# Hybrid layer with retention, state-space branch, cross-attention and feed-forward

A Trainium2 kernel in raw Bass, and a series of changes to it. Each change is traced through the code, then its result is given.

The kernel streams weight chunks from DRAM through a ring of four `raw` slots. ScalarE copies each chunk into `w_hi`, VectorE subtracts to get `w_lo`, and the PE multiplies them in `gemm` into alternating halves of the four-bank `acc`. While the matmuls of one column group run, `slots` on ScalarE and VectorE and the hooks in `gemm` do the other work, such as retention heads, gating, the state-space groups, attention and normalisation, through `ptr` and `pss` in PSUM and shared regions of SBUF. Counting semaphores order the engines against one another. Within VectorE, where one operation reads what an earlier one wrote, `dve.drain()` or a wait on another engine's reply gives the order.

## The inputs

The reference program's inputs, by name, type and shape:

~~~text
x: float32 [1, 256, 2048]
mem: float32 [1, 256, 2048]
norm_mix_w: float32 [1, 2048]
w_in: float32 [1, 2048, 20544]
conv_w: float32 [1, 4, 6144]
conv_b: float32 [1, 6144]
dt_bias: float32 [1, 64]
a_log: float32 [1, 64]
d_skip: float32 [1, 64]
ret_norm_w: float32 [1, 2048]
ssd_norm_w: float32 [1, 4096]
w_ret_out: float32 [1, 2048, 2048]
w_ssd_out: float32 [1, 4096, 2048]
w_mix_out: float32 [1, 2048, 2048]
norm_xa_w: float32 [1, 2048]
mem_norm_w: float32 [1, 2048]
w_xq: float32 [1, 2048, 2048]
w_xkv: float32 [1, 2048, 4096]
w_xo: float32 [1, 2048, 2048]
norm_ff_w: float32 [1, 2048]
w_ff1: float32 [1, 2048, 8192]
w_ff2: float32 [1, 8192, 2048]
final_norm_w: float32 [2048]
~~~

## The kernel

This version passes the check below. Parts that the changes do not touch are left out, as marked.

~~~python
import math
from contextlib import ExitStack
import numpy as np
import concourse.bass as bass
from concourse import mybir
F32 = mybir.dt.float32
F32R = mybir.dt.float32r
ALU = mybir.AluOpType
ACT = mybir.ActivationFunctionType
AX = mybir.AxisListType
ds = bass.ds
P = 128
D = 2048
T = 256
NT = T // P
KT = D // P
EPS = 1e-6
HEADS, DK, DV = 8, 128, 256
INNER, SH, SP_, SG, SN = 4096, 64, 64, 8, 128
RH = SH // SG
CONV = INNER + 2 * SG * SN
XH, XD = 4, 512
FF = 8192
N = 512
CK = 2
RAW, RING, LEAD = 4, 4, 3
# ... lines 27 to 34 left out
V_MIX, V_XA, V_MEM, V_FF, V_RET, V_SSD, V_CB, V_CW = 0, 16, 32, 48, 64, 80, 112, 160
V_ALL = V_CW + 4 * (CONV // P)
C_ID, C_TRI, C_TGT, C_ONE, C_COS, C_SIN, C_ZETA, C_XI = 0, 128, 256, 384, 512, 640, 768, 776
C_ALL = 784
PHASES = [("qkv", 8, 8), ("gate", 4, 8), ("sig_a", 4, 8), ("ret_out", 4, 8), ("dt", 0, 8), ("bc", 4, 8),
          ("xz", 16, 8), ("sig_b", 4, 8), ("ssd_out", 4, 16), ("mix", 4, 8), ("xv", 4, 8), ("kq", 8, 8),
          ("xo", 4, 8), ("ff1a", 8, 8), ("ff2a", 4, 16), ("ff1b", 8, 8), ("ff2b", 4, 16)]
CHUNK, GROUP = {}, {}
# ... lines 43 to 47 left out
CPG = {n: s for n, _, s in PHASES}
COUNT = {n: k for n, k, _ in PHASES}
CHUNKS = _c
PACKS, SPLITS = {}, {}
_c = _g = 0
for _n, _k, _s in [("x", 8, 8), ("gate", 8, 8), ("bc", 8, 0), ("xz", 48, 16), ("ssd_out", 8, 8), ("mem", 8, 8),
                   ("mix", 8, 8), ("kq", 24, 8), ("xo", 8, 8), ("ff1a", 16, 16), ("ff1b", 16, 16)]:
    PACKS[_n], SPLITS[_n] = _c, _g
    _c += _k
    _g += _s
AT_RET, AT_SSD, AT_MEM, AT_XA, AT_FF, AT_HID, AT_X = 0, 0, 0, 16, 0, 16, 32
def hybrid_layer(nc, x, mem, w_in, conv_w, conv_b, dt_bias, a_log, d_skip, norm_mix_w, ret_norm_w, ssd_norm_w,
                 w_ret_out, w_ssd_out, w_mix_out, norm_xa_w, mem_norm_w, w_xq, w_xkv, w_xo, norm_ff_w, w_ff1,
                 w_ff2, final_norm_w, consts, decay, merged_dram, out):
    with ExitStack() as ctx:
        def sb(name, shape, dt=F32):
            return ctx.enter_context(nc.sbuf_tensor(name, shape, dt))
        def sem(name):
            return ctx.enter_context(nc.semaphore(name))
# ... lines 67 to 77 left out
        dstate = sb("dstate", [P, SH])
        small = sb("small", [P, 128])
        reg_a = sb("reg_a", [P, 4096])
        reg_b = sb("reg_b", [P, 4096])
# ... lines 82 to 85 left out
        acc = ctx.enter_context(nc.psum_tensor("acc", [P, 4 * N], F32))
        ptr = ctx.enter_context(nc.psum_tensor("ptr", [P, 2, N], F32))
        pss = ctx.enter_context(nc.psum_tensor("pss", [P, 2, N], F32))
        ident = cst[:, C_ID:C_ID + P]
        tri = cst[:, C_TRI:C_TRI + P]
        tri_gt = cst[:, C_TGT:C_TGT + P]
        ones = cst[:, C_ONE:C_ONE + P]
        cos = cst[:, C_COS:C_COS + P].rearrange("p (t a d) -> p t a d", t=NT, a=1)
        sin = cst[:, C_SIN:C_SIN + P].rearrange("p (t a d) -> p t a d", t=NT, a=1)
        ss_x, rs_x = small[:, 0:2], small[:, 2:4]
        ss_mem, rs_mem = small[:, 4:6], small[:, 6:8]
        ss_xa4, ss_xa, rs_xa = small[:, 8:16], small[:, 16:18], small[:, 18:20]
        ss_ff4, ss_ff, rs_ff = small[:, 20:28], small[:, 28:30], small[:, 30:32]
        ss_out, rs_out = small[:, 32:34], small[:, 34:36]
        ss_g, rs_g = small[:, 36:38], small[:, 38:40]
        mx, nmx, sm, rsm = small[:, 40:42], small[:, 42:44], small[:, 44:46], small[:, 46:48]
        bnst = small[:, 48:60].rearrange("p (t s) -> p t s", t=NT)
        bnag = small[:, 60:64]
        mv = small[:, 64:96]
        rgn = small[:, 96:112]
        dec_t = reg_c[:, 0:1024].rearrange("p (h i) -> p h i", h=HEADS)
        qkv = reg_c[:, 1024:2048].rearrange("p (t n) -> p t n", t=NT)
        rot_a = reg_c[:, 2048:2560].rearrange("p (t a d) -> p t a d", t=NT, a=4)
        rot_b = reg_c[:, 2560:3072].rearrange("p (t a d) -> p t a d", t=NT, a=4)
        rot = reg_c[:, 3072:3584].rearrange("p (t a d) -> p t a d", t=NT, a=4)
        rotm = reg_c[:, 3072:3584].rearrange("p (t a n) -> p t a n", t=NT, a=2)
        q_t, k_t = reg_c[:, 3584:3840], reg_c[:, 3840:4096]
        k_z = reg_a[:, 0:128]
        s_t = reg_a[:, 128:384].rearrange("p (c i) -> p c i", c=NT)
        kv_sb, cross_sb = reg_a[:, 384:640], reg_a[:, 640:896]
        y_ret = reg_b[:, :].rearrange("p (t n) -> p t n", t=NT)
        gated = reg_a[:, 0:1024].rearrange("p (t n) -> p t n", t=NT)
        sig_a = reg_c[:, :].rearrange("p (t n) -> p t n", t=NT)
        merged = sig_a
        bc_t = reg_a[:, :].rearrange("p (j n) -> p j n", j=16)
# ... lines 121 to 145 left out
        acc_read = sem("acc_read")
        tp_done = sem("tp_done")
        tp_hi = sem("tp_hi")
        tp_read = sem("tp_read")
# ... lines 150 to 157 left out
        rotated, kz_ready, qk_turned, qk_copied = (sem(n) for n in ("rotated", "kz_ready", "qk_turned", "qk_copied"))
        scores_done, decayed, kv_copied = (sem(n) for n in ("scores_done", "decayed", "kv_copied"))
        inner_done, cross_copied, y_stored = (sem(n) for n in ("inner_done", "cross_copied", "y_stored"))
        gated_ready = sem("gated_ready")
        dt_1, dt_2, dt_3, dt_4, dt_5 = (sem(f"dt_{j}") for j in range(1, 6))
# ... lines 163 to 167 left out
        dtri_ready, seg_done, exp_done, mt_ready = (sem(n) for n in ("dtri_ready", "seg_done", "exp_done", "mt_ready"))
        states_done, prev_ready, ydiag_done, yoff_done = (
            sem(n) for n in ("states_done", "prev_ready", "ydiag_done", "yoff_done"))
        y_added, y_gated, gss_done, gvar_done, gsqrt_done, grs_done, y_ready = (
            sem(n) for n in ("y_added", "y_gated", "gss_done", "gvar_done", "gsqrt_done", "grs_done", "y_ready"))
# ... lines 173 to 176 left out
        def need(eng, s, value):
            if isinstance(value, int) and value <= 0:
                return
            eng.wait_ge(s, value)
# ... lines 181 to 184 left out
        def acc_both(i):
            if isinstance(i, int):
                a = acc[:, (i % 2) * 2 * N:(i % 2 + 1) * 2 * N]
            else:
                a = acc[:, ds((i % 2) * (2 * N), 2 * N)]
            return a.rearrange("p (t n) -> p t n", t=NT)
        def group_end(phase, i):
            return CHUNK[phase] + CPG[phase] * (i + 1)
# ... lines 193 to 196 left out
        def tile_rows(w):
            return w.rearrange("(k p) n -> p k n", p=P)
        block = ctx.enter_context(nc.Block())
        @block.sync
        def _(sp):
# ... lines 202 to 250 left out
            with sp.Fori(0, 4) as i:
                plain("ssd_out", w_ssd_out[0], ds(i * N, N), i)
            with sp.Fori(0, 4) as i:
                plain("mix", w_mix_out[0], ds(i * N, N), i)
# ... lines 255 to 306 left out
        def _(pe):
            def turn(dst, src):
                return pe.transpose(dst, src, ident)
            def pack_start(m):
                need(pe, tp_read, m - 1)
            def split_pack(m, b, cols):
                pack_start(m)
                for k in range(2):
                    for t in range(NT):
                        last = turn(ptr[:, b, k * T + t * P:k * T + (t + 1) * P], cols(k, t))
                last.then_inc(tp_done, 1)
            def gemm(phase, i, at, hooks, parity=None, ready=None, lhs_at=0):
                par = i if parity is None else parity
                n0 = CHUNK[phase] + CPG[phase] * i
                need(pe, acc_read, GROUP[phase] + i - 1)
                for c in range(CPG[phase]):
# ... lines 323 to 336 left out
                    last.then_inc(w_used, 1)
                    for step in hooks.get(c, ()):
                        step()
            pe.wait_ge(in_cst, 16)
# ... lines 341 to 357 left out
            def ret_scores(i):
                pe.wait_ge(qk_copied, i + 1)
                pe.wait_ge(kz_ready, i + 1)
                need(pe, decayed, i)
                need(pe, kv_copied, i)
                for c in range(NT):
# ... lines 364 to 367 left out
            def ret_inner(i):
                pe.wait_ge(decayed, i + 1)
                pe.wait_ge(kv_copied, i + 1)
                need(pe, y_stored, i)
                for c in range(NT):
                    pe.matmul(ptr[:, 0, c * DV:(c + 1) * DV], s_t[:, c, :], qkv[:, c, 2 * DK:],
                              start=True, stop=True)
                pe.matmul(ptr[:, 1, 0:DV], q_t[:, P:2 * P], kv_sb, start=True, stop=True).then_inc(inner_done, 1)
            def retention(i):
                return {0: [lambda: qk_turn(i)], 2: [lambda: ret_scores(i)], 4: [lambda: ret_inner(i)]}
# ... lines 378 to 385 left out
            def gate(i):
                return {2: [lambda: gate_packs(i)]}
# ... lines 388 to 415 left out
            def nat_packs(m):
                for j in range(2):
                    split_pack(m + j, j, lambda k, t: nat[:, t, (2 * j + k) * P:(2 * j + k + 1) * P])
            def bc_turn(i):
                pe.wait_ge(acc_read, GROUP["bc"] + i + 1)
                nat_packs(PACKS["bc"] + 2 * i)
# ... lines 422 to 424 left out
            def xs_turn(g):
                pe.wait_ge(acc_read, GROUP["xz"] + 2 * g + 1)
                nat_packs(PACKS["xz"] + 6 * g)
            def xs_back(g):
                pe.wait_ge(xs_act, g + 1)
                for t in range(NT):
                    pack_start(PACKS["xz"] + 6 * g + 2 + t)
                    for q in range(4):
                        last = turn(ptr[:, t, q * P:(q + 1) * P], conv[:, q, t * P:(t + 1) * P])
                    last.then_inc(tp_done, 1)
            def ssd_cb(g):
                pe.wait_ge(bcg_ready, g + 1)
# ... lines 437 to 455 left out
            def ssd_diag(g, c):
# ... lines 457 to 461 left out
                for r in range(RH):
                    last = pe.matmul(ptr[:, 0, r * SP_:(r + 1) * SP_], e_m[c][:, r * P:(r + 1) * P],
                                     xdt[:, c, r * SP_:(r + 1) * SP_], start=True, stop=True)
                last.then_inc(ydiag_done, 1)
            def ssd_off(g):
                pe.wait_ge(prev_ready, g + 1)
                pe.matmul(ptr[:, 1, :], bcg[:, 1, P:2 * P], prev, start=True, stop=True).then_inc(yoff_done, 1)
# ... lines 469 to 473 left out
            def during_z(g):
                return {2: [lambda: xs_turn(g)], 6: [lambda: xs_back(g)]}
# ... lines 476 to 493 left out
            def merge_turn(i):
                pe.wait_ge(merged_ready, i + 1)
                nat_packs(PACKS["ssd_out"] + 2 * i)
            gemm("ssd_out", 0, AT_SSD, {}, ready={0: PACKS["xz"] + 48})
            with pe.Fori(1, 4) as i:
                gemm("ssd_out", i, AT_SSD, {2: [lambda: merge_turn(i - 1)]})
            def mem_packs(lo, hi):
                for m in range(lo, hi):
# ... lines 502 to 505 left out
            def h_turn(phase, base, i):
                pe.wait_ge(hg_ready, base + i + 1)
                nat_packs(PACKS[phase] + 2 * i)
            gemm("mix", 0, AT_X, {1: [lambda: merge_turn(3)], 5: [lambda: mem_packs(0, 2)],
                                  6: [lambda: mem_packs(2, 5)], 7: [lambda: mem_packs(5, 8)]},
                 ready={0: PACKS["ssd_out"] + 6, 6: PACKS["ssd_out"] + 8})
            with pe.Fori(1, 4) as i:
                gemm("mix", i, AT_X, {1: [lambda: h_turn("mix", 0, i - 1)]})
# ... lines 514 to 516 left out
            def k_turn(n):
                pe.wait_ge(acc_read, GROUP["kq"] + 2 * n + 1)
                nat_packs(PACKS["kq"] + 6 * n)
            def q_turn(n):
                pe.wait_ge(acc_read, GROUP["kq"] + 2 * n + 2)
                nat_packs(PACKS["kq"] + 6 * n + 2)
# ... lines 523 to 548 left out
            def attention(n):
                return {0: [lambda: q_turn(n)], 1: [lambda: x_scores(n)], 2: [lambda: p_turn(n)],
                        3: [lambda: p_v(n)], 4: [lambda: o_packs(n)]}
# ... lines 552 to 579 left out
        def _(act):
            def copy(o, i, scale=1.0):
                return act.activation(o, i, ACT.Copy, scale=scale)
            def split_hi(phase, i, c):
# ... lines 584 to 588 left out
                copy(w_hi[:, s, :], raw[:, s, :]).then_inc(hi_ready, 1)
            def slots(phase, i, hooks, final=False):
                for c in range(CPG[phase]):
                    if not (final and c + LEAD >= CPG[phase]):
                        split_hi(phase, i, c)
                    for step in hooks.get(c, ()):
                        step()
            def group_ready(phase, i):
                act.wait_ge(w_used, group_end(phase, i))
                need(act, acc_read, GROUP[phase] + i)
            def hi_pack(phase, m, b, at, col=None, sp_=None):
                act.wait_ge(tp_done, PACKS[phase] + m + 1)
                if col is None:
                    o = acts_hi[:, at:at + 2, :] if isinstance(at, int) else acts_hi[:, ds(at, 2), :]
# ... lines 603 to 622 left out
            def root(n, v):
                act.wait_ge(var_done, n)
                act.activation(v, v, ACT.Sqrt).then_inc(sqrt_done, 1)
            def qkv_copy(i):
                group_ready("qkv", i)
                need(act, inner_done, i)
                need(act, rotated, i)
                if isinstance(i, int) and i == 0:
                    act.wait_ge(rs_done, 1)
                for t in range(NT):
                    last = copy(qkv[:, t, :], acc_of(i, t), rs_x[:, t:t + 1])
                last.then_inc(acc_read, 1)
            def qk_copy(i):
                act.wait_ge(qk_turned, i + 1)
                copy(q_t, pss[:, 0, 0:T], DK ** -0.5)
                copy(k_t, pss[:, 0, T:2 * T]).then_inc(qk_copied, 1)
            def kv_copy(i):
                act.wait_ge(scores_done, i + 1)
                act.wait_ge(decayed, i + 1)
                copy(kv_sb, pss[:, 1, T:T + DV]).then_inc(kv_copied, 1)
            def cross_copy(i):
                act.wait_ge(inner_done, i + 1)
                need(act, y_stored, i)
                xi = cst[:, C_XI + i:C_XI + i + 1] if isinstance(i, int) else cst[:, ds(i + C_XI, 1)]
                copy(cross_sb, ptr[:, 1, 0:DV], xi).then_inc(cross_copied, 1)
            def retention(i):
                return {0: [lambda: qkv_copy(i)], 1: [lambda: qk_copy(i)], 3: [lambda: kv_copy(i)],
                        5: [lambda: cross_copy(i)]}
            slots("qkv", 0, {0: [lambda: root(1, rs_x)]})
            with act.Fori(1, HEADS) as i:
                slots("qkv", i, retention(i - 1))
            def gate_silu(i):
                group_ready("gate", i)
                need(act, tp_done, PACKS["gate"] + 2 * i)
                for t in range(NT):
                    last = act.activation(gated[:, t, :], acc_of(i, t), ACT.Silu, scale=rs_x[:, t:t + 1])
                last.then_inc(acc_read, 1)
            def gate_hi(i):
                for j in range(2):
                    hi_pack("gate", 2 * i + j, j, 4 * i + (AT_RET + 2 * j), 4 * i + (V_RET + 2 * j))
            def gate(i):
                return {0: [lambda: gate_silu(i)], 3: [lambda: gate_hi(i)]}
# ... lines 665 to 685 left out
            def dt_ln():
                act.wait_ge(dt_3, 1)
                act.activation(wk[:, 3], wk[:, 2], ACT.Ln).then_inc(dt_4, 1)
# ... lines 689 to 692 left out
            def ds_exp_():
                act.wait_ge(ds_ready, 1)
                act.activation(dstate[:, :], dstate[:, :], ACT.Exp).then_inc(ds_exp, 1)
            def nat_copy(phase, i, m, scale, parity=None):
                group_ready(phase, i)
                need(act, tp_done, m)
                for t in range(NT):
                    last = copy(nat[:, t, :], acc_of(i if parity is None else parity, t), scale[:, t:t + 1])
# ... lines 701 to 705 left out
            def bc(i):
                return {0: [lambda: nat_copy("bc", i, PACKS["bc"] + 2 * i, rs_x)], 6: [lambda: bc_silu(i)]}
# ... lines 708 to 717 left out
            def xs_silu(g):
                act.wait_ge(xconv_done, 2 * g + 2)
                act.activation(conv, conv, ACT.Silu).then_inc(xs_act, 1)
            def xs_nat(g):
                need(act, xdt_ready, g)
                for t in range(NT):
                    act.wait_ge(tp_done, PACKS["xz"] + 6 * g + 3 + t)
                    copy(xs_n[:, t, :], ptr[:, t, :]).then_inc(tp_read, 1)
            def z_silu(g):
                group_ready("xz", 2 * g + 1)
                need(act, y_gated, g)
                for t in range(NT):
                    last = act.activation(s_z[:, t, :], acc_of(1, t), ACT.Silu, scale=rs_x[:, t:t + 1])
                last.then_inc(acc_read, 1)
            def bn_copy(g):
                act.wait_ge(cb_done, g + 1)
                need(act, states_done, g)
                copy(bn_sb, ptr[:, 0, 0:P]).then_inc(bn_ready, 1)
            def seg_exp(g, c):
                act.wait_ge(seg_done, 2 * g + c + 1)
                need(act, ydiag_done, 2 * g)
                act.activation(e_m[c].rearrange("p (h n) -> p h n", h=2), pss[:, :, :], ACT.Exp) \
                    .then_inc(exp_done, 1)
            def prev_copy(g):
                act.wait_ge(states_done, g + 1)
                copy(prev, ptr[:, 1, :]).then_inc(prev_ready, 1)
            def y_squares(g):
                act.wait_ge(y_gated, g + 1)
                for t in range(NT):
                    last = act.activation(junk[:, :], y_ssd[:, t, :], ACT.Square, accum_out=ss_g[:, t:t + 1])
                    act.drain() if t == 0 else None
                last.then_inc(gss_done, 1)
            def y_scale(g):
                act.wait_ge(gvar_done, g + 1)
                act.activation(rs_g, rs_g, ACT.Sqrt).then_inc(gsqrt_done, 1)
                act.wait_ge(grs_done, g + 1)
                for t in range(NT):
                    last = copy(y_ssd[:, t, :], y_ssd[:, t, :], rs_g[:, t:t + 1])
                last.then_inc(y_ready, 1)
            def ssd_hi(g):
                for j in range(2):
                    hi_pack("xz", 6 * g + 4 + j, j, 4 * g + (AT_SSD + 2 * j), 4 * g + (V_SSD + 2 * j))
            def during_z(g):
                return {1: [lambda: xs_copy(g)], 5: [lambda: xs_silu(g)], 7: [lambda: xs_nat(g)]}
# ... lines 762 to 777 left out
            def sig_b_first():
                act.wait_ge(tp_done, PACKS["xz"] + 48)
                sig_to("sig_b", 0, sig_b)
            slots("sig_b", 1, {1: [sig_b_first]})
            with act.Fori(2, 4) as i:
                slots("sig_b", i, {1: [lambda: sig_to("sig_b", i - 1, sig_b)]})
            def merge_hi(i):
                for j in range(2):
                    hi_pack("ssd_out", 2 * i + j, j, 4 * i + (AT_X + 2 * j))
            slots("ssd_out", 0, {1: [lambda: sig_to("sig_b", 3, sig_b)]})
            with act.Fori(1, 4) as i:
                slots("ssd_out", i, {3: [lambda: merge_hi(i - 1)]})
            def mem_squares():
                act.wait_ge(in_mem, 16)
# ... lines 792 to 797 left out
            def mem_hi(lo, hi):
                for m in range(lo, hi):
                    hi_pack("mem", m, m % 2, AT_MEM + 2 * m, V_MEM + 2 * m)
# ... lines 801 to 809 left out
            def h_hi(phase, i, at, col):
                for j in range(2):
                    hi_pack(phase, 2 * i + j, j, 4 * i + (at + 2 * j), 4 * i + (col + 2 * j))
            def mix(i):
                return {0: [lambda: h_save(0, i, ss_xa4)], 2: [lambda: h_hi("mix", i, AT_XA, V_XA)]}
# ... lines 815 to 832 left out
            def k_copy(n):
                m = PACKS["mix"] + 8 if isinstance(n, int) and n == 0 else n * 6 + (PACKS["kq"] - 2)
                nat_copy("kq", 2 * n, m, rs_mem, parity=0)
            def turned(m, n, dst, prior=None):
                for j in range(2):
                    act.wait_ge(tp_done, PACKS["kq"] + 6 * n + m + j + 1)
                    copy(dst[:, 2 * j:2 * j + 2, :], ptr[:, j, :].rearrange("p (k n) -> p k n", k=2)) \
                        .then_inc(tp_read, 1)
            def k_turned(n):
                need(act, xscores_done, n)
                turned(0, n, kx_t)
            def q_copy(n):
                nat_copy("kq", 2 * n + 1, PACKS["kq"] + 6 * n + 2, rs_xa, parity=1)
            def q_turned(n):
                turned(2, n, qx_t)
# ... lines 848 to 854 left out
            def p_copy(n):
                act.wait_ge(pt_done, n + 1)
                copy(prob_t, pss[:, 1, :]).then_inc(pt_copied, 1)
            def o_hi(n):
                for j in range(2):
                    hi_pack("kq", 6 * n + 4 + j, j, 4 * n + (AT_X + 2 * j))
# ... lines 861 to 868 left out
            def xo(i):
                return {0: [lambda: h_save(4, i, ss_ff4)], 2: [lambda: h_hi("xo", i, AT_FF, V_FF)]}
# ... lines 871 to 885 left out
            def up(phase, i):
                return {0: [lambda: relu(phase, i)], 2: [lambda: sq_hi(phase, i)]}
# ... lines 888 to 904 left out
                last = act.activation(reg_c[:, D:2 * D], hres[:, t, :], ACT.Square, accum_out=ss_out[:, t:t + 1])
                act.drain() if t == 0 else None
            last.then_inc(ss_done, 1)
            root(6, rs_out)
        @block.vector
        def _(dve):
            def tt(o, a, b, op):
                return dve.tensor_tensor(o, a, b, op)
            def split_lo(phase, i, c):
                n = CHUNK[phase] + CPG[phase] * i + c + LEAD
                s = (c + LEAD) % RAW
                dve.wait_ge(hi_ready, n + 1)
                tt(w_lo[:, s, :], raw[:, s, :], w_hi[:, s, :].bitcast(F32), ALU.subtract).then_inc(lo_ready, 1)
            def slots(phase, i, hooks, final=False):
                for c in range(CPG[phase]):
                    if not (final and c + LEAD >= CPG[phase]):
                        split_lo(phase, i, c)
                    if c in hooks:
                        dve.drain()
                    for step in hooks.get(c, ()):
                        step()
            def group_ready(phase, i):
                dve.wait_ge(w_used, group_end(phase, i))
                need(dve, acc_read, GROUP[phase] + i)
            def lo_pack(split, m, b, at, col=None):
                dve.wait_ge(tp_hi, SPLITS[split] + m + 1)
                if col is None:
                    a = slice(at, at + 2) if isinstance(at, int) else ds(at, 2)
                    tt(acts_lo[:, a, :], ptr[:, b, :].rearrange("p (k n) -> p k n", k=2),
                       acts_hi[:, a, :].bitcast(F32), ALU.subtract).then_inc(tp_read, 1)
                    return
                for k in range(2):
                    a, v = at + k, col + k
                    if isinstance(a, int):
                        lo, hi = acts_lo[:, a, :], acts_hi[:, a, :]
                    else:
                        lo = acts_lo[:, ds(a, 1), :].rearrange("p a n -> p (a n)")
                        hi = acts_hi[:, ds(a, 1), :].rearrange("p a n -> p (a n)")
                    sc = vec[:, v:v + 1] if isinstance(v, int) else vec[:, ds(v, 1)]
                    last = dve.scalar_tensor_tensor(lo, ptr[:, b, k * T:(k + 1) * T], sc, hi.bitcast(F32),
                                                    ALU.mult, ALU.subtract)
                last.then_inc(tp_read, 1)
            def mean_square(ss, out_, width):
                return dve.tensor_scalar(out_, ss, 1.0 / width, EPS, ALU.mult, ALU.add)
            def rstd(n, v):
                dve.wait_ge(sqrt_done, n)
                dve.reciprocal(v, v).then_inc(rs_done, 1)
                dve.drain()
            dve.wait_ge(vec_turned, 1)
            dve.tensor_copy(vec[:, :], pss[:, 0, 0:V_ALL]).then_inc(vec_ready, 1)
            for n in range(LEAD):
                dve.wait_ge(hi_ready, n + 1)
                tt(w_lo[:, n, :], raw[:, n, :], w_hi[:, n, :].bitcast(F32), ALU.subtract).then_inc(lo_ready, 1)
            dve.drain()
            for m in range(8):
                lo_pack("x", m, m % 2, AT_X + 2 * m, V_MIX + 2 * m)
            dve.wait_ge(ss_done, 1)
            mean_square(ss_x, rs_x, D).then_inc(var_done, 1)
            def rotate(i):
                dve.wait_ge(acc_read, GROUP["qkv"] + i + 1)
                need(dve, qk_turned, i)
                need(dve, scores_done, i)
                qk = qkv[:, :, 0:2 * DK].rearrange("p t (a d) -> p t a d", a=4)
                tt(rot_a, qk, cos.broadcast_to([P, NT, 4, DK // 2]), ALU.mult)
                tt(rot_b, qk, sin.broadcast_to([P, NT, 4, DK // 2]), ALU.mult)
                dve.drain()
                a2 = rot_a.rearrange("p t (a h) d -> p (t a) h d", h=2)
                b2 = rot_b.rearrange("p t (a h) d -> p (t a) h d", h=2)
                r2 = rot.rearrange("p t (a h) d -> p (t a) h d", h=2)
                tt(r2[:, :, 0, :], a2[:, :, 0, :], b2[:, :, 1, :], ALU.subtract)
                tt(r2[:, :, 1, :], a2[:, :, 1, :], b2[:, :, 0, :], ALU.add).then_inc(rotated, 1)
                dve.drain()
                z = cst[:, C_ZETA + i:C_ZETA + i + 1] if isinstance(i, int) else cst[:, ds(i + C_ZETA, 1)]
                dve.tensor_scalar(k_z, rotm[:, 0, 1, :], z, None, ALU.mult).then_inc(kz_ready, 1)
            def decay_scores(i):
                dve.wait_ge(scores_done, i + 1)
                need(dve, inner_done, i)
                d = dec_t[:, i:i + 1, :] if isinstance(i, int) else dec_t[:, ds(i, 1), :]
                tt(s_t, pss[:, 1, 0:T].rearrange("p (c n) -> p c n", c=NT), d.broadcast_to([P, NT, P]), ALU.mult) \
                    .then_inc(decayed, 1)
            def ret_y(i):
                dve.wait_ge(inner_done, i + 1)
                cols = slice(i * DV, (i + 1) * DV) if isinstance(i, int) else ds(i * DV, DV)
                dve.tensor_copy(y_ret[:, 0, cols], ptr[:, 0, 0:DV])
                dve.wait_ge(cross_copied, i + 1)
                tt(y_ret[:, 1, cols], ptr[:, 0, DV:2 * DV], cross_sb, ALU.add)
                dve.drain()
                for t in range(NT):
                    dve.bn_stats(bnst[:, t, :], y_ret[:, t, cols])
                dve.drain()
                for t in range(NT):
                    dve.bn_aggr(bnag[:, 2 * t:2 * t + 2], bnst[:, t, :])
                dve.drain()
                m = mv[:, 4 * i:4 * i + 4] if isinstance(i, int) else mv[:, ds(i * 4, 4)]
                dve.tensor_copy(m, bnag).then_inc(y_stored, 1)
                dve.drain()
            def retention(i):
                return {0: [lambda: rotate(i)], 3: [lambda: decay_scores(i)], 5: [lambda: ret_y(i)]}
            slots("qkv", 0, {1: [lambda: rstd(1, rs_x), lambda: dve.wait_ge(in_dec, 16)]})
            with dve.Fori(1, HEADS) as i:
                slots("qkv", i, retention(i - 1))
            def head_vars():
                v = mv.rearrange("p (j s) -> p j s", s=2)[:, :, 1]
                dve.tensor_scalar(rgn, v, EPS, None, ALU.add).then_inc(var_done, 1)
            def gate_mul(i):
                for t in range(NT):
                    for h in range(2):
                        if isinstance(i, int):
                            y = y_ret[:, t, i * N + h * DV:i * N + (h + 1) * DV]
                            j = 4 * i + 2 * h + t
                            mu, r = mv[:, 2 * j:2 * j + 1], rgn[:, j:j + 1]
                        else:
                            y = y_ret[:, t, ds(i * N + h * DV, DV)]
                            mu, r = mv[:, ds(i * 8 + (4 * h + 2 * t), 1)], rgn[:, ds(i * 4 + (2 * h + t), 1)]
                        dve.tensor_scalar(y, y, mu, r, ALU.subtract, ALU.mult)
                dve.drain()
# ... lines 1021 to 1026 left out
            def gate(i):
                return {0: [lambda: gate_mul(i)], 3: [lambda: gate_lo(i)]}
# ... lines 1029 to 1096 left out
            def bc_conv(i):
                need(dve, bc_ready, i)
                for j in range(2):
                    dve.wait_ge(tp_done, PACKS["bc"] + 2 * i + j + 1)
                    conv_pack(j, 2 * j, i * 4 + (INNER // P + 2 * j)).then_inc(tp_read, 1)
                dve.drain()
# ... lines 1103 to 1109 left out
            def xs_conv(g, j):
                if j == 0:
                    need(dve, yoff_done, g)
                dve.wait_ge(tp_done, PACKS["xz"] + 6 * g + j + 1)
                conv_pack(j, 2 * j, g * 4 + 2 * j).then_inc(tp_read, 1)
                dve.drain()
                dve.nop().then_inc(xconv_done, 1)
            def heads3(ap):
                return ap.rearrange("p (r d) -> p r d", r=RH)
            def xdt_mul(g):
                dve.wait_ge(tp_read, PACKS["xz"] + 6 * g + 4)
                need(dve, ydiag_done, 2 * g)
                for t in range(NT):
                    tt(heads3(xdt[:, t, :]), heads3(xs_n[:, t, :]), by_head(dtt[:, t, :], g, SP_), ALU.mult)
                need(dve, tp_done, PACKS["xz"] + 6 * g)
                for t in range(NT):
                    tt(heads3(y_ssd[:, t, :]), heads3(xs_n[:, t, :]), by_head(headrow[:, 2, :], g, SP_), ALU.mult)
# ... lines 1127 to 1136 left out
                dve.wait_ge(bn_ready, g + 1)
                tt(cbm, ptr[:, 0, P:3 * P].rearrange("p (c l) -> p c l", c=NT),
                   tri.rearrange("p (a l) -> p a l", a=1).broadcast_to([P, NT, P]), ALU.mult) \
                    .then_inc(cbm_ready, 1)
            def decay_cb(g, c):
                dve.wait_ge(exp_done, 2 * g + c + 1)
                e3 = e_m[c].rearrange("p (r l) -> p r l", r=RH)
                tt(e3, e3, cbm[:, c:c + 1, :].broadcast_to([P, RH, P]), ALU.mult).then_inc(mt_ready, 1)
            def add_y0(g):
                dve.wait_ge(ydiag_done, 2 * g + 1)
                tt(y_ssd[:, 0, :], ptr[:, 0, :], y_ssd[:, 0, :], ALU.add).then_inc(y_added, 1)
            def add_off(g):
                dve.wait_ge(yoff_done, g + 1)
                tt(heads3(junk[:, :]), heads3(ptr[:, 1, :]), by_head(eacs[:, :], g, SP_), ALU.mult)
                dve.drain()
                tt(y_ssd[:, 1, :], junk[:, :], y_ssd[:, 1, :], ALU.add).then_inc(y_added, 1)
            def add_y1(g):
                dve.drain()
                dve.wait_ge(ydiag_done, 2 * g + 2)
                tt(y_ssd[:, 1, :], ptr[:, 0, :], y_ssd[:, 1, :], ALU.add).then_inc(y_added, 1)
                dve.drain()
                dve.wait_ge(acc_read, GROUP["xz"] + 2 * g + 2)
                tt(y_ssd, y_ssd, s_z, ALU.mult).then_inc(y_gated, 1)
            def y_rstd(g):
                dve.wait_ge(gss_done, g + 1)
                mean_square(ss_g, rs_g, N).then_inc(gvar_done, 1)
                dve.wait_ge(gsqrt_done, g + 1)
                dve.reciprocal(rs_g, rs_g).then_inc(grs_done, 1)
            def ssd_lo(g):
                for j in range(2):
                    lo_pack("xz", 2 * g + j, j, 4 * g + (AT_SSD + 2 * j), 4 * g + (V_SSD + 2 * j))
            def during_z(g):
                return {3: [lambda: xs_conv(g, 0)], 4: [lambda: xs_conv(g, 1)], 7: [lambda: xdt_mul(g)]}
            def during_xs(g):
                return {0: [lambda: tri_da(g, 0), lambda: mask_cb(g)], 1: [lambda: tri_da(g, 1)],
                        2: [lambda: decay_cb(g, 0)], 4: [lambda: decay_cb(g, 1), lambda: add_y0(g)],
# ... lines 1173 to 1177 left out
                        out_.setdefault(c, []).extend(steps)
                return out_
            def before_ssd():
                dve.wait_ge(ds_exp, 1)
                dve.wait_ge(m_stored, 16)
            slots("xz", 0, {3: [lambda: bc_conv(3), before_ssd]})
            slots("xz", 1, during_z(0))
            with dve.Fori(1, SG) as g:
                slots("xz", g * 2, during_xs(g - 1))
                slots("xz", g * 2 + 1, join({0: [lambda: ssd_lo(g - 1)]}, during_z(g)))
            slots("sig_b", 0, join(during_xs(SG - 1), {7: [lambda: ssd_lo(SG - 1)]}))
            with dve.Fori(1, 4) as i:
                slots("sig_b", i, {})
            def merge(i):
                group_ready("ssd_out", i)
                cols = slice(i * N, (i + 1) * N) if isinstance(i, int) else ds(i * N, N)
                tt(sig_b[:, :, cols], acc_both(i), sig_b[:, :, cols], ALU.mult).then_inc(acc_read, 1)
                dve.drain()
                need(dve, tp_done, PACKS["ssd_out"] + 2 * i)
                tt(nat[:, :, :], sig_b[:, :, cols], merged[:, :, cols], ALU.add).then_inc(merged_ready, 1)
            def merge_lo(i):
                for j in range(2):
                    lo_pack("ssd_out", 2 * i + j, j, 4 * i + (AT_X + 2 * j))
            slots("ssd_out", 0, {5: [lambda: dve.wait_ge(in_m, 16)]})
            with dve.Fori(1, 4) as i:
                slots("ssd_out", i, {1: [lambda: merge(i - 1)], 3: [lambda: merge_lo(i - 1)]})
            def mem_lo(lo, hi):
                for m in range(lo, hi):
                    lo_pack("mem", m, m % 2, AT_MEM + 2 * m, V_MEM + 2 * m)
            def sum4(ss4, pattern, out_, width):
                dve.tensor_reduce(out_, ss4.rearrange(pattern, t=NT), axis=AX.X, op=ALU.add)
                dve.drain()
                mean_square(out_, out_, width).then_inc(var_done, 1)
            def mem_var():
                dve.wait_ge(ss_done, 2)
                sum4(ss_ff4, "p (t j) -> p t j", rs_mem, D)
            def h_add(phase, base, i, m):
                group_ready(phase, i)
                need(dve, tp_done, m)
                need(dve, h_saved, base + i)
                cols = slice(i * N, (i + 1) * N) if isinstance(i, int) else ds(i * N, N)
# ... lines 1219 to 1222 left out
            def mix_add(i):
                first = isinstance(i, int) and i == 0
                h_add("mix", 0, i, PACKS["ssd_out"] + 8 if first else PACKS["mix"] + 2 * i)
                dve.drain()
                dve.nop().then_inc(hg_ready, 1)
# ... lines 1228 to 1230 left out
            def mix(i):
                return {0: [lambda: mix_add(i)], 2: [lambda: h_lo("mix", i, AT_XA, V_XA)]}
            with dve.Fori(1, 4) as i:
                slots("mix", i, mix(i - 1))
            def xa_var():
                dve.wait_ge(h_saved, 4)
                sum4(ss_xa4, "p (j t) -> p t j", rs_xa, D)
            slots("xv", 0, {**mix(3), 4: [xa_var], 6: [lambda: rstd(4, rs_xa)]})
            with dve.Fori(1, 4) as i:
                slots("xv", i, {})
            def softmax_max(n):
                dve.wait_ge(xscores_done, n + 1)
                dve.reduce_max(mx, pss[:, 0, :].rearrange("p (t m) -> p t m", t=NT), AX.X)
                dve.drain()
                dve.tensor_scalar(nmx, mx, -(XD ** -0.5), None, ALU.mult).then_inc(nmx_ready, 1)
            def o_scale(n):
                dve.wait_ge(prob_ready, n + 1)
                dve.reciprocal(rsm, sm)
                dve.drain()
                dve.wait_ge(pv_done, n + 1)
                need(dve, tp_done, PACKS["kq"] + 6 * n)
                for t in range(NT):
                    last = dve.tensor_scalar(o_n[:, t, :], pss[:, t, :], rsm[:, t:t + 1], None, ALU.mult)
                last.then_inc(o_ready, 1)
            def o_lo(n):
                for j in range(2):
                    lo_pack("kq", 2 * n + j, j, 4 * n + (AT_X + 2 * j))
            def attention(n):
                return {1: [lambda: softmax_max(n)], 3: [lambda: o_scale(n)], 5: [lambda: o_lo(n)]}
            slots("kq", 0, {})
            slots("kq", 1, {})
            with dve.Fori(1, XH) as n:
                slots("kq", n * 2, attention(n - 1))
                slots("kq", n * 2 + 1, {})
            slots("xo", 0, attention(XH - 1))
            def xo_add(i):
                first = isinstance(i, int) and i == 0
                h_add("xo", 4, i, PACKS["kq"] + 24 if first else PACKS["xo"] + 2 * i)
                dve.drain()
                dve.nop().then_inc(hg_ready, 1)
            def xo(i):
                return {0: [lambda: xo_add(i)], 2: [lambda: h_lo("xo", i, AT_FF, V_FF)]}
# ... lines 1273 to 1277 left out
            def square(phase, i):
                dve.wait_ge(acc_read, GROUP[phase] + i + 1)
                need(dve, tp_done, (PACKS["xo"] + 8 if isinstance(i, int) and i == 0 and phase == "ff1a"
                                    else PACKS[phase] + 2 * i))
                tt(sq_n, nat[:, :, :], nat[:, :, :], ALU.mult).then_inc(sq_ready, 1)
# ... lines 1283 to 1285 left out
            def up(phase, i):
                return {0: [lambda: square(phase, i)], 2: [lambda: sq_lo(phase, i)]}
# ... lines 1288 to 1291 left out
            slots("ff1a", 0, {**xo(3), 4: [ff_var], 6: [lambda: rstd(5, rs_ff)]})
            with dve.Fori(1, 8) as i:
                slots("ff1a", i, up("ff1a", i - 1))
            slots("ff2a", 0, up("ff1a", 7))
            with dve.Fori(1, 4) as i:
                slots("ff2a", i, {1: [lambda: down_add("ff2a", i - 1)]})
            slots("ff1b", 0, {1: [lambda: down_add("ff2a", 3)]})
            with dve.Fori(1, 8) as i:
                slots("ff1b", i, up("ff1b", i - 1))
            slots("ff2b", 0, up("ff1b", 7))
            with dve.Fori(1, 3) as i:
                slots("ff2b", i, {1: [lambda: down_add("ff2b", i - 1)]})
            slots("ff2b", 3, {1: [lambda: down_add("ff2b", 2)]}, final=True)
            down_add("ff2b", 3)
            dve.wait_ge(ss_done, 3)
            mean_square(ss_out, rs_out, D).then_inc(var_done, 1)
            rstd(6, rs_out)
            dve.wait_ge(in_fn, 16)
            for t in range(NT):
                dve.scalar_tensor_tensor(hres[:, t, :], hres[:, t, :], rs_out[:, t:t + 1], fnw,
                                         ALU.mult, ALU.mult).then_inc(h_done, 1)
def constants():
    f = np.float32
    c = np.zeros((P, C_ALL), f)
    i = np.arange(P)
    c[:, C_ID:C_ID + P] = np.eye(P, dtype=f)
    c[:, C_TRI:C_TRI + P] = i[:, None] <= i[None, :]
    c[:, C_TGT:C_TGT + P] = i[:, None] > i[None, :]
    c[:, C_ONE:C_ONE + P] = 1.0
    half = DK // 2
    inv = np.exp(f(-math.log(10000.0)) * np.arange(half, dtype=f) / f(half)).astype(f)
    ang = (np.arange(T, dtype=f)[:, None] * inv[None, :]).astype(f)
    for at, fn in ((C_COS, np.cos), (C_SIN, np.sin)):
        c[:, at:at + P] = fn(ang.astype(np.float64)).astype(f).reshape(NT, P, half).transpose(1, 0, 2).reshape(P, P)
    log_g = np.log(f(1.0) - np.exp2(f(-5.0) - np.arange(HEADS, dtype=f))).astype(f)
# ... lines 1327 to 1332 left out
_INS = ['x', 'mem', 'w_in', 'conv_w', 'conv_b', 'dt_bias', 'a_log', 'd_skip', 'norm_mix_w', 'ret_norm_w',
        'ssd_norm_w', 'w_ret_out', 'w_ssd_out', 'w_mix_out', 'norm_xa_w', 'mem_norm_w', 'w_xq', 'w_xkv', 'w_xo',
        'norm_ff_w', 'w_ff1', 'w_ff2', 'final_norm_w']
def kernel(**inputs):
# ... lines 1337 to 1340 left out
    def give(name, a):
        arrays[f"in_{name}"] = a
        args[name] = nc.dram_tensor(f"in_{name}", a.shape, mybir.dt.from_np(a.dtype), kind="ExternalInput").ap()
# ... lines 1344 to 1348 left out
    args["merged_dram"] = nc.dram_tensor("merged_dram", (P, NT * D), F32, kind="Internal").ap()
    args["out"] = nc.dram_tensor("out_0", (1, T, D), F32, kind="ExternalOutput").ap()
# ... lines 1351 to 1354 left out
~~~

## The check

Each version is built for the chip and then run in the instruction-level simulator with its race detector on. The run must end, and the outputs must be finite and agree with the reference within bounds. A version can fail by a data race (a PSUM bank conflict among them), a semaphore race, a deadlock, NaN or inf, wrong values, a read of memory that it has not written, or a refusal by the build. The simulator fills memory that was never written with NaN and refuses most reads of bytes that still belong to an earlier tile.

## Change 1, to the kernel above

~~~diff
--- before.py
+++ after.py
@@ -100,7 +100,6 @@
         ss_g, rs_g = small[:, 36:38], small[:, 38:40]
         mx, nmx, sm, rsm = small[:, 40:42], small[:, 42:44], small[:, 44:46], small[:, 46:48]
         bnst = small[:, 48:60].rearrange("p (t s) -> p t s", t=NT)
-        bnag = small[:, 60:64]
         mv = small[:, 64:96]
         rgn = small[:, 96:112]
         dec_t = reg_c[:, 0:1024].rearrange("p (h i) -> p h i", h=HEADS)
@@ -949,7 +948,6 @@
             def rstd(n, v):
                 dve.wait_ge(sqrt_done, n)
                 dve.reciprocal(v, v).then_inc(rs_done, 1)
-                dve.drain()
             dve.wait_ge(vec_turned, 1)
             dve.tensor_copy(vec[:, :], pss[:, 0, 0:V_ALL]).then_inc(vec_ready, 1)
             for n in range(LEAD):
@@ -993,10 +991,9 @@
                     dve.bn_stats(bnst[:, t, :], y_ret[:, t, cols])
                 dve.drain()
                 for t in range(NT):
-                    dve.bn_aggr(bnag[:, 2 * t:2 * t + 2], bnst[:, t, :])
-                dve.drain()
-                m = mv[:, 4 * i:4 * i + 4] if isinstance(i, int) else mv[:, ds(i * 4, 4)]
-                dve.tensor_copy(m, bnag).then_inc(y_stored, 1)
+                    m = mv[:, 4 * i + 2 * t:4 * i + 2 * t + 2] if isinstance(i, int) else mv[:, ds(i * 4 + 2 * t, 2)]
+                    last = dve.bn_aggr(m, bnst[:, t, :])
+                last.then_inc(y_stored, 1)
                 dve.drain()
             def retention(i):
                 return {0: [lambda: rotate(i)], 3: [lambda: decay_scores(i)], 5: [lambda: ret_y(i)]}
@@ -1151,8 +1148,8 @@
                 dve.drain()
                 tt(y_ssd[:, 1, :], junk[:, :], y_ssd[:, 1, :], ALU.add).then_inc(y_added, 1)
             def add_y1(g):
-                dve.drain()
                 dve.wait_ge(ydiag_done, 2 * g + 2)
+                dve.drain()
                 tt(y_ssd[:, 1, :], ptr[:, 0, :], y_ssd[:, 1, :], ALU.add).then_inc(y_added, 1)
                 dve.drain()
                 dve.wait_ge(acc_read, GROUP["xz"] + 2 * g + 2)
@@ -1192,8 +1189,8 @@
                 group_ready("ssd_out", i)
                 cols = slice(i * N, (i + 1) * N) if isinstance(i, int) else ds(i * N, N)
                 tt(sig_b[:, :, cols], acc_both(i), sig_b[:, :, cols], ALU.mult).then_inc(acc_read, 1)
-                dve.drain()
                 need(dve, tp_done, PACKS["ssd_out"] + 2 * i)
+                dve.drain()
                 tt(nat[:, :, :], sig_b[:, :, cols], merged[:, :, cols], ALU.add).then_inc(merged_ready, 1)
             def merge_lo(i):
                 for j in range(2):
@@ -1246,9 +1243,9 @@
             def o_scale(n):
                 dve.wait_ge(prob_ready, n + 1)
                 dve.reciprocal(rsm, sm)
-                dve.drain()
                 dve.wait_ge(pv_done, n + 1)
                 need(dve, tp_done, PACKS["kq"] + 6 * n)
+                dve.drain()
                 for t in range(NT):
                     last = dve.tensor_scalar(o_n[:, t, :], pss[:, t, :], rsm[:, t:t + 1], None, ALU.mult)
                 last.then_inc(o_ready, 1)
@@ -1306,6 +1303,7 @@
             dve.wait_ge(ss_done, 3)
             mean_square(ss_out, rs_out, D).then_inc(var_done, 1)
             rstd(6, rs_out)
+            dve.drain()
             dve.wait_ge(in_fn, 16)
             for t in range(NT):
                 dve.scalar_tensor_tensor(hres[:, t, :], hres[:, t, :], rs_out[:, t:t + 1], fnw,
~~~

The change writes `bn_aggr` straight into `mv` without `bnag`, moves the drains in `add_y1`, `merge` and `o_scale` below their waits, and moves the drain in `rstd` to after the final `rstd(6, rs_out)`. Two things are to be checked: whether both `bn_aggr` results are complete in `mv` before VectorE reads them, and whether a drain separates every `rstd` reciprocal from VectorE's reads of its result.

Each `bn_aggr` writes two columns of `mv`, starting at `4 * i + 2 * t`. Over 8 heads and 2 tiles that is 32 columns, exactly `small[:, 64:96]`, in the order the copy from `bnag` gave. A `dve.drain()` after `bn_stats` covers `bnst`. The second `bn_aggr` raises `y_stored`, and another `dve.drain()` closes `ret_y`. `head_vars` and `gate_mul` read `mv` behind that drain, so both results are complete.

`gate_mul` is the first step of `gate(i)` at chunk 0, and `slots` issues `dve.drain()` under `if c in hooks:` before a chunk's steps. The reciprocal into `rgn` is therefore finished when `gate_mul` reads it. The other printed hook calls of `rstd` have no VectorE computation after them in their chunk's steps, so the same drain stands before any later step. `rstd(6, rs_out)` stands outside `slots`; the new drain follows it at once, ahead of the closing `scalar_tensor_tensor`.

The moved drains still stand between write and read: `y_ssd[:, 1, :]` in `add_y1`, `sig_b` in `merge`, `rsm` in `o_scale`. A drain waits for VectorE alone, so placing it after a wait closes no circle.

Verdict: it passes the check.

Result: the version passed the check.

## Change 2, to the kernel above

~~~diff
--- before.py
+++ after.py
@@ -949,7 +949,6 @@
             def rstd(n, v):
                 dve.wait_ge(sqrt_done, n)
                 dve.reciprocal(v, v).then_inc(rs_done, 1)
-                dve.drain()
             dve.wait_ge(vec_turned, 1)
             dve.tensor_copy(vec[:, :], pss[:, 0, 0:V_ALL]).then_inc(vec_ready, 1)
             for n in range(LEAD):
@@ -1306,6 +1305,7 @@
             dve.wait_ge(ss_done, 3)
             mean_square(ss_out, rs_out, D).then_inc(var_done, 1)
             rstd(6, rs_out)
+            dve.drain()
             dve.wait_ge(in_fn, 16)
             for t in range(NT):
                 dve.scalar_tensor_tensor(hres[:, t, :], hres[:, t, :], rs_out[:, t:t + 1], fnw,
~~~

The change deletes the `dve.drain()` at the end of `rstd` and adds one after the call `rstd(6, rs_out)`. Two things are to be checked: whether every earlier `rstd` result that VectorE itself reads, such as `rgn` in `gate_mul`, is complete before that read, and whether the reciprocal into `rs_out` is complete before the closing `scalar_tensor_tensor` reads it.

`rstd` now ends at `dve.reciprocal(v, v).then_inc(rs_done, 1)`. Printed hook calls are `rstd(1, rs_x)` at chunk 1 of "qkv", `rstd(4, rs_xa)` at chunk 6 of "xv" and `rstd(5, rs_ff)` at chunk 6 of "ff1a". In each chunk no VectorE computation follows the call in the step list, and steps of a later chunk start behind the `dve.drain()` that `slots` issues under `if c in hooks:`. The `split_lo` calls in between read `raw` and `w_hi`. `gate_mul`, which reads `rgn[:, j:j + 1]`, is the first step of `gate(i)` at chunk 0, so that drain stands directly before it and the reciprocal into `rgn` is complete.

The last call lies outside `slots`. VectorE's order there is `mean_square` raising `var_done`, the wait for `sqrt_done` at 6, the reciprocal, the added `dve.drain()`, the wait on `in_fn`, then two `scalar_tensor_tensor` operations for `NT` = 2. ScalarE's `root(6, rs_out)` needs `var_done` at 6, raised before the wait, so the reciprocal runs. The drain holds VectorE until it has finished, and both tiles read a complete `rs_out`.

Verdict: it passes the check.

Result: the version passed the check.

## Change 3, on top of change 1

~~~diff
--- before.py
+++ after.py
@@ -637,7 +637,6 @@
                 copy(k_t, pss[:, 0, T:2 * T]).then_inc(qk_copied, 1)
             def kv_copy(i):
                 act.wait_ge(scores_done, i + 1)
-                act.wait_ge(decayed, i + 1)
                 copy(kv_sb, pss[:, 1, T:T + DV]).then_inc(kv_copied, 1)
             def cross_copy(i):
                 act.wait_ge(inner_done, i + 1)
@@ -734,7 +733,7 @@
                 copy(bn_sb, ptr[:, 0, 0:P]).then_inc(bn_ready, 1)
             def seg_exp(g, c):
                 act.wait_ge(seg_done, 2 * g + c + 1)
-                need(act, ydiag_done, 2 * g)
+                need(act, ydiag_done, 2 * g + c - 1)
                 act.activation(e_m[c].rearrange("p (h n) -> p h n", h=2), pss[:, :, :], ACT.Exp) \
                     .then_inc(exp_done, 1)
             def prev_copy(g):
@@ -918,8 +917,6 @@
                 for c in range(CPG[phase]):
                     if not (final and c + LEAD >= CPG[phase]):
                         split_lo(phase, i, c)
-                    if c in hooks:
-                        dve.drain()
                     for step in hooks.get(c, ()):
                         step()
             def group_ready(phase, i):
~~~

The change drops the `decayed` wait from `kv_copy`, changes the `ydiag_done` count in `seg_exp` to `2 * g + c - 1`, and removes the drain before hooks in VectorE's `slots`. Two things are to be checked: whether `scores_done` alone gives `kv_copy` all the ordering it needs against `decay_scores` in `pss`, and whether the reciprocal into `rgn` is complete before `gate_mul` reads `rgn`.

`decay_scores` on VectorE reads `pss[:, 1, 0:T]`, columns 0 to 255, and `kv_copy` on ScalarE reads `pss[:, 1, T:T + DV]`, columns 256 to 511. Row 1 of `pss` is 512 fp32 values, 2048 bytes, one bank, and both reads cover 128 partitions. In the version it starts from, `kv_copy` also waited for `decayed` at `i + 1`, which `decay_scores` raises on completion. Now both start from `scores_done` at `i + 1`, both at chunk 3, and neither waits for the other. The Trainium skill, page "PSUM — Partial Sum Buffer", states that two engines on one bank and quadrant collide, reads against reads included, and that the hardware does not arbitrate. At head 0 the two reads are unordered.

`rstd` already lacks its drain, and `slots` now loses the one before `gate_mul`, so no printed drain covers the read of `rgn`, a second fault. It lies in phase "gate", behind "qkv", so the bank conflict is met first. The `seg_exp` counts, `2 * g - 1` and `2 * g`, still cover the previous group's reads of `e_m[0]` and `e_m[1]`.

Verdict: it fails with a data race.

Result: the version failed with a data race.

~~~text
PsumBankConflict: PSUM bank conflict (core 0): DVE READ(pss) and the earlier Activation READ(pss) both use PSUM bank 7, partitions 0-31, and nothing orders them: the earlier instruction is Activation instruction #39 and engine DVE is only synchronized with Activation instructions through #38. Two engines may not access one 2048-byte PSUM bank within the same 32-partition quadrant at the same time, reads included and whether or not their bytes overlap (here partitions 0-127 on Activation and 0-127 on DVE): the bank is one single-ported RAM per partition and the hardware does not arbitrate. On trn2 the NEFF runs to completion and NRT reports TRAINIUM_NC_ERROR_TYPE_PSUM_COLLISION (NRT_EXEC_COMPLETED_WITH_ERR, code 1004), a colliding read can return corrupted data and a colliding Activation or DVE write is mostly dropped; measured for every pairing of a PE write, an Activation read or write and a DVE read or write in one block, clean across quadrants and across banks. Order the two with a semaphore wait, or put them on different banks. (neuron-cc's scheduler fences such pairs, in a pass concourse does not run; Tile serializes the accesses to each PSUM bank.)
[cut]
~~~

## Change 4, on top of change 1

~~~diff
--- before.py
+++ after.py
@@ -100,6 +100,7 @@
         ss_g, rs_g = small[:, 36:38], small[:, 38:40]
         mx, nmx, sm, rsm = small[:, 40:42], small[:, 42:44], small[:, 44:46], small[:, 46:48]
         bnst = small[:, 48:60].rearrange("p (t s) -> p t s", t=NT)
+        bnag = small[:, 60:64]
         mv = small[:, 64:96]
         rgn = small[:, 96:112]
         dec_t = reg_c[:, 0:1024].rearrange("p (h i) -> p h i", h=HEADS)
@@ -948,6 +949,7 @@
             def rstd(n, v):
                 dve.wait_ge(sqrt_done, n)
                 dve.reciprocal(v, v).then_inc(rs_done, 1)
+                dve.drain()
             dve.wait_ge(vec_turned, 1)
             dve.tensor_copy(vec[:, :], pss[:, 0, 0:V_ALL]).then_inc(vec_ready, 1)
             for n in range(LEAD):
@@ -1148,8 +1150,8 @@
                 dve.drain()
                 tt(y_ssd[:, 1, :], junk[:, :], y_ssd[:, 1, :], ALU.add).then_inc(y_added, 1)
             def add_y1(g):
+                dve.drain()
                 dve.wait_ge(ydiag_done, 2 * g + 2)
-                dve.drain()
                 tt(y_ssd[:, 1, :], ptr[:, 0, :], y_ssd[:, 1, :], ALU.add).then_inc(y_added, 1)
                 dve.drain()
                 dve.wait_ge(acc_read, GROUP["xz"] + 2 * g + 2)
@@ -1189,8 +1191,8 @@
                 group_ready("ssd_out", i)
                 cols = slice(i * N, (i + 1) * N) if isinstance(i, int) else ds(i * N, N)
                 tt(sig_b[:, :, cols], acc_both(i), sig_b[:, :, cols], ALU.mult).then_inc(acc_read, 1)
+                dve.drain()
                 need(dve, tp_done, PACKS["ssd_out"] + 2 * i)
-                dve.drain()
                 tt(nat[:, :, :], sig_b[:, :, cols], merged[:, :, cols], ALU.add).then_inc(merged_ready, 1)
             def merge_lo(i):
                 for j in range(2):
@@ -1243,9 +1245,9 @@
             def o_scale(n):
                 dve.wait_ge(prob_ready, n + 1)
                 dve.reciprocal(rsm, sm)
+                dve.drain()
                 dve.wait_ge(pv_done, n + 1)
                 need(dve, tp_done, PACKS["kq"] + 6 * n)
-                dve.drain()
                 for t in range(NT):
                     last = dve.tensor_scalar(o_n[:, t, :], pss[:, t, :], rsm[:, t:t + 1], None, ALU.mult)
                 last.then_inc(o_ready, 1)
@@ -1303,7 +1305,6 @@
             dve.wait_ge(ss_done, 3)
             mean_square(ss_out, rs_out, D).then_inc(var_done, 1)
             rstd(6, rs_out)
-            dve.drain()
             dve.wait_ge(in_fn, 16)
             for t in range(NT):
                 dve.scalar_tensor_tensor(hres[:, t, :], hres[:, t, :], rs_out[:, t:t + 1], fnw,
~~~

The change restores the `bnag` definition, the drain inside `rstd` and the earlier drain positions in `add_y1`, `merge` and `o_scale`, removes the drain after `rstd(6, rs_out)`, and keeps `bn_aggr` writing into `mv`. Two things are to be checked: whether both `bn_aggr` results are complete in `mv` before VectorE reads them, and whether `rs_out` is complete before the closing `scalar_tensor_tensor` reads it.

`ret_y` runs `bn_stats` for both tiles, then `dve.drain()`, then two `bn_aggr` operations into `mv[:, 4 * i + 2 * t:4 * i + 2 * t + 2]` or its `ds` form. For head 7 and t = 1 the columns are 30 and 31, the last two of `small[:, 64:96]`. The second operation raises `y_stored`, and a `dve.drain()` after it covers both. `head_vars` takes the variances and `gate_mul` the means from `mv` behind that drain, so both results are complete. The restored `bnag` names columns 60 to 63, and `ret_y` neither writes nor reads it.

`rstd` again ends in `dve.drain()`. At the last call the order is the wait for `sqrt_done` at 6, the reciprocal into `rs_out`, that drain, `dve.wait_ge(in_fn, 16)`, then `scalar_tensor_tensor`. One drain lies between write and read, so `rs_out` is complete.

In `add_y1`, `merge` and `o_scale` the drain now precedes the wait. It still follows the writes of `y_ssd[:, 1, :]`, `sig_b` and `rsm` and precedes their reads.

Verdict: it passes the check.

Result: the version passed the check.
